# A change to a kernel

A Trainium2 kernel in raw Bass for eight cores. Each change is traced through the code before it is run; then its result is given, and at the end why.

## The inputs

From the reference program:

~~~python
D_MODEL = 1024
BATCH = 16
SEQ = 2048
DEPTH = 1
CHUNK = 64
MLSTM_HEADS = 4
MLSTM_HEAD_DIM = 256
MLSTM_DIM = MLSTM_HEADS * MLSTM_HEAD_DIM
FOX_HEADS = 16
FOX_HEAD_DIM = 64
FOX_DIM = FOX_HEADS * FOX_HEAD_DIM
Q_BLOCK = 128
FFN_DIM = 2816
CONV_WIDTH = 3
EPS = 1e-6
IN_SPLITS = (MLSTM_DIM, MLSTM_DIM, MLSTM_DIM, MLSTM_DIM, MLSTM_HEADS, MLSTM_HEADS,
             FOX_DIM, FOX_DIM, FOX_DIM, FOX_HEADS, D_MODEL, D_MODEL)
IN_COLS = sum(IN_SPLITS)
def setup_inputs(seed: int = 0) -> dict:
    key = jax.random.key(seed)
    ks = jax.random.split(key, 24)
    def nrm(k, shape, scale):
        return jax.random.normal(k, shape, jnp.float32) * scale
    L = DEPTH
    return {
        "x": nrm(ks[0], (BATCH, SEQ, D_MODEL), 1.0),
        "c": nrm(ks[1], (BATCH, D_MODEL), 1.0),
        "w_ada": nrm(ks[2], (L, D_MODEL, 6 * D_MODEL), 0.02),
        "b_ada": nrm(ks[3], (L, 6 * D_MODEL), 0.01),
        "norm1_w": 1.0 + nrm(ks[4], (L, D_MODEL), 0.02),
        "w_in": nrm(ks[5], (L, D_MODEL, IN_COLS), D_MODEL ** -0.5),
        "b_mlstm_i": nrm(ks[6], (L, MLSTM_HEADS), 0.1),
        "b_mlstm_f": jnp.linspace(3.0, 6.0, MLSTM_HEADS, dtype=jnp.float32) + nrm(ks[7], (L, MLSTM_HEADS), 0.1),
        "mlstm_norm_w": 1.0 + nrm(ks[8], (L, MLSTM_DIM), 0.02),
        "b_fox_f": jnp.linspace(1.0, 5.0, FOX_HEADS, dtype=jnp.float32) + nrm(ks[9], (L, FOX_HEADS), 0.1),
        "fox_q_norm_w": 1.0 + nrm(ks[10], (L, FOX_HEAD_DIM), 0.02),
        "fox_k_norm_w": 1.0 + nrm(ks[11], (L, FOX_HEAD_DIM), 0.02),
        "w_branch_mlstm": nrm(ks[12], (L, MLSTM_DIM, D_MODEL), MLSTM_DIM ** -0.5),
        "w_branch_fox": nrm(ks[13], (L, FOX_DIM, D_MODEL), FOX_DIM ** -0.5),
        "w_out": nrm(ks[14], (L, D_MODEL, D_MODEL), D_MODEL ** -0.5),
        "norm2_w": 1.0 + nrm(ks[15], (L, D_MODEL), 0.02),
        "w_up": nrm(ks[16], (L, D_MODEL, 2 * FFN_DIM), D_MODEL ** -0.5),
        "conv_w": nrm(ks[17], (L, CONV_WIDTH, 2 * FFN_DIM), CONV_WIDTH ** -0.5),
        "conv_b": nrm(ks[18], (L, 2 * FFN_DIM), 0.01),
        "w_down": nrm(ks[19], (L, FFN_DIM, D_MODEL), FFN_DIM ** -0.5),
    }
~~~

## The kernel

This version passes the check below. Parts that the changes do not touch are left out, as marked.

~~~python
import contextlib
import itertools
import numpy as np
import concourse.bass as bass
import concourse.mybir as mybir
from concourse.bass_utils import run_bass_kernel_spmd
F32 = mybir.dt.float32
BF16 = mybir.dt.bfloat16
AF = mybir.ActivationFunctionType
ALU = mybir.AluOpType
NCORES = 8
S = 2048
NB = 16
D = 1024
KC = 8
FF = 2816
NF = 22
# ... lines 18 to 20 left out
B2, H4, P8, J16 = range(2), range(4), range(8), range(NB)
NG = ("a", "b")
class Sig:
    def __init__(self, nc, st, name, keys):
        self.h = st.enter_context(nc.semaphore(name))
        self.at = {k: i + 1 for i, k in enumerate(keys)}
# ... lines 27 to 29 left out
class Landed:
    def __init__(self, nc, st, name, per=1):
        self.h = st.enter_context(nc.semaphore(name))
        self.per = per
    def nth(self, n):
        return 16 * self.per * n
def prod(*a):
    return list(itertools.product(*a))
def build_program():
# ... lines 39 to 62 left out
    w_in_v = w_in.rearrange("(k p) n -> p k n", p=128)
    w_ada_v = w_ada.rearrange("(k p) n -> p k n", p=128)
    w_bm_v = w_bm.rearrange("(k p) n -> p k n", p=128)
    w_bf_v = w_bf.rearrange("(k p) n -> p k n", p=128)
    w_out_v = w_out.rearrange("(k p) n -> p k n", p=128)
    w_up_v = w_up.rearrange("(k p) n -> p k n", p=128)
    w_down_v = w_down.rearrange("(k p) n -> p k n", p=128)
# ... lines 70 to 76 stand in the diff
        ident_f = SB(st0, "ident_f", [128, 128], F32)
        maskb = SB(st0, "maskb", [128, 128], BF16)
        mask01 = SB(st0, "mask01", [128, 128], F32)
        bdones = SB(st0, "bdones", [128, 128], BF16)
        sel = SB(st0, "sel", [4, 512], F32)
        tmpc = SB(st0, "tmpc", [128, 512], F32)
        mask4 = SB(st0, "mask4", [128, 512], F32)
        cT_sb = SB(st0, "cT_sb", [128, KC, 2], F32)
        sc = SB(st0, "sc", [128, KC, 2], BF16)
        badaT = SB(st0, "badaT", [128, 48], F32)
        n1w = SB(st0, "n1w", [128, KC], F32)
        n2w = SB(st0, "n2w", [128, KC], F32)
        mnw = SB(st0, "mnw", [128, KC], F32)
        bi = SB(st0, "bi", [4, 1], F32)
        nbf20 = SB(st0, "nbf20", [20, 1], F32)
        fqw_s = SB(st0, "fqw_s", [128, 1], F32)
        fkw_s = SB(st0, "fkw_s", [128, 1], F32)
        convw = SB(st0, "convw", [128, 44, 3], F32)
        convb = SB(st0, "convb", [128, 44], F32)
        adaT = SB(st0, "adaT", [128, 48, 2], F32)
        a1 = SB(st0, "a1", [128, KC, 2], F32)
        a2 = SB(st0, "a2", [128, KC, 2], F32)
        grow = SB(st0, "grow", [2, 2048], F32)
        hT = SB(st0, "hT", [128, KC, S], BF16)
# ... lines 101 to 173 left out
                t1 = [SB(st, f"t1{i}", [128, 512], F32) for i in range(2)]
                t2 = [SB(st, f"t2{i}", [128, 512], F32) for i in range(2)]
            with contextlib.ExitStack() as st:
                g1bc = SB(st, "g1bc", [128, D], F32)
                xr = [SB(st, f"xr{i}", [128, D], F32) for i in range(2)]
                x1 = [SB(st, f"x1{i}", [128, D], F32) for i in range(3)]
                xn["b"], junk["b"], stt["b"] = norm_bufs(st, "b")
# ... lines 181 to 195 stand in the diff
        w5src = {"bm": (w_bm_v, 0), "bf": (w_bf_v, 0), "ga": (w_in_v, O_GA), "gb": (w_in_v, O_GB)}
        def sig(name, keys):
            return Sig(nc, st0, name, keys)
        def landed(name, per=1):
            return Landed(nc, st0, name, per)
        s_stage = st0.enter_context(nc.semaphore("s_stage"))
# ... lines 202 to 211 left out
        nkeys = [(b, t, j) for b in B2 for t in NG for j in J16]
# ... lines 213 to 216 left out
        s_tp = sig("s_tp", [(*k, hf) for k in nkeys for hf in range(2)])
        s_evA = sig("s_evA", nkeys)
        s_evB = sig("s_evB", nkeys)
        s_pr2 = sig("s_pr2", prod(B2, J16, range(2)))
        s_x1m = sig("s_x1m", prod(B2, J16, range(2)))
        s_x1 = sig("s_x1", prod(B2, J16))
        s_gb = sig("s_gb", prod(B2, range(2), range(2)))
        s_gbc = sig("s_gbc", prod(B2, range(2), range(2)))
# ... lines 225 to 243 left out
        s_dt = sig("s_dt", prod(B2, H4, J16, "DE"))
# ... lines 245 to 250 left out
        s_upd = sig("s_upd", prod(B2, H4, J16, range(2)))
        s_o = sig("s_o", prod(B2, H4, J16))
        s_Cf = sig("s_Cf", prod(B2, H4, J16, range(2)))
        s_Cb = sig("s_Cb", prod(B2, H4, range(1, NB)))
        s_oS = sig("s_oS", prod(B2, H4, J16))
        s_ss = sig("s_ss", prod(B2, H4, J16))
        s_den = sig("s_den", prod(B2, H4, ("nd", "m1", "m2", "r", "v1", "v2", "fac")))
        s_var = sig("s_var", prod(B2, H4, ("ln", "exp")))
        s_hm = sig("s_hm", prod(B2, H4, J16))
        s_ht = sig("s_ht", prod(B2, H4, J16))
        s_hte = sig("s_hte", prod(B2, H4, J16))
# ... lines 262 to 283 left out
        s_hg = sig("s_hg", ct)
        l_w5 = {n: [landed(f"l_w5{n}{i}") for i in range(2)] for n in ("bm", "bf", "ga", "gb")}
        l_wot = landed("l_wot", 2)
        s_br = sig("s_br", [(*k, n) for k in ct for n in ("bm", "bf", "ga", "gb")])
        s_bs = sig("s_bs", [(*k, n) for k in ct for n in ("ga", "gb")])
        s_bt = sig("s_bt", [(*k, n) for k in ct for n in ("t1", "t2", "mg")])
# ... lines 290 to 308 stand in the diff
        def stage_end(e, n):
            e.drain().then_inc(s_stage, 1)
            e.wait_ge(s_stage, 5 * n)
        def stage_no(b, k):
            return 1 + 16 * b + k
        def pe_program(e):
            def group(out_ap, pairs, signal=None):
                n = len(pairs)
                for i, (l, r) in enumerate(pairs):
                    m = e.matmul(out_ap, lhsT=l, rhs=r, start=(i == 0), stop=(i == n - 1))
                if signal is not None:
                    m.then_inc(signal, 1)
                return m
            def transposes(b, t, j):
                s2 = j % 2
                e.wait_ge(s_xn.h, s_xn[b, t, j])
                for hf in range(2):
                    tb = 4 + 2 * hf + s2
                    if j >= 2:
                        ev = (s_evA, s_evB)[hf]
                        e.wait_ge(ev.h, ev[b, t, j - 2])
                    for c in range(4):
                        m = e.transpose(out=bkb(tb)[:, c * 128:(c + 1) * 128], in_=xn[t][s2][:, (4 * hf + c) * 128:(4 * hf + c + 1) * 128], identity=ident_bf[:])
                    m.then_inc(s_tp.h, 1)
            def gate_rows(b, g):
                for hf in range(2):
                    group(bk[6 + hf][:], [(sel[0:2, b * 128:(b + 1) * 128], grow[0:2, g * 1024 + hf * 512:g * 1024 + (hf + 1) * 512])], s_gb.h)
            def gates(b, w):
                n = 2 * b + (w == "f") + 1
                e.wait_ge(l_wi.h, l_wi.nth(n))
                e.wait_ge(l_wf.h, l_wf.nth(n))
                for t in range(4):
                    ts_ = slice(t * 512, (t + 1) * 512)
                    if t >= 2:
                        e.wait_ge(s_gev.h, s_gev[b, w, t - 2, "f"])
                    group(bk[t % 2][0:4, :], [(wi[w][:, k, :], hT[:, k, ts_]) for k in range(KC)], s_gmm.h)
                    group(bk[2 + t % 2][0:20, :], [(wf[w][:, k, :], hT[:, k, ts_]) for k in range(KC)], s_gmm.h)
# ... lines 346 to 354 left out
            def head(b, h):
                sl = h % 2
                n = 2 * b + h // 2 + 1
                for t5 in range(5):
                    c0, c1 = t5 * 512, min(S + 1, (t5 + 1) * 512)
                    if t5 >= 2:
                        e.wait_ge(s_Gbe.h, s_Gbe[b, h, t5 - 2])
                    group(bk[6 + t5 % 2][:, 0:c1 - c0], [(sel[0:4, h * 128:(h + 1) * 128], Grow[0:4, c0:c1])], s_Gb.h)
                pj = 0
                for w_, l_ in ((wq, "q"), (wk, "k")):
                    e.wait_ge(l_mw[l_][sl].h, l_mw[l_][sl].nth(n))
                    for c in range(2):
                        for t in range(4):
                            if pj >= 2:
                                e.wait_ge(s_mev.h, s_mev[b, h, pj - 2])
                            group(bk[4 + pj % 2][:], [(w_[sl][:, k, c * 128:(c + 1) * 128], hT[:, k, t * 512:(t + 1) * 512]) for k in range(KC)], s_mpj.h)
                            pj += 1
                e.wait_ge(l_mw["v"][sl].h, l_mw["v"][sl].nth(n))
                for j2 in range(NB // 2):
                    e.wait_ge(s_mev.h, s_mev[b, h, pj - 2])
                    for jj in range(2):
                        j = j2 * 2 + jj
                        m = group(bk[4 + pj % 2][:, jj * 256:(jj + 1) * 256], [(hT[:, k, j * 128:(j + 1) * 128], wv[sl][:, k, :]) for k in range(KC)])
# ... lines 378 to 380 left out
                for g4 in range(4):
# ... lines 382 to 385 left out
                    for jj in range(4):
                        j = g4 * 4 + jj
                        for c in range(2):
                            m = e.transpose(out=bkb(6 + g4 % 2)[:, jj * 256 + c * 128:jj * 256 + (c + 1) * 128], in_=kT[:, c, j * 128:(j + 1) * 128], identity=ident_bf[:])
                    m.then_inc(s_kt.h, 1)
                for g4 in range(4):
                    for jj in range(4):
                        js = slice((g4 * 4 + jj) * 128, (g4 * 4 + jj + 1) * 128)
                        m = group(bk[g4][:, jj * 128:(jj + 1) * 128], [(kT[:, c, js], qT[:, c, js]) for c in range(2)])
# ... lines 395 to 423 left out
            def fox(b):
# ... lines 425 to 430 left out
                def proj(p):
                    sl = p % 2
                    n = 4 * b + p // 2 + 1
                    for w_, l_ in ((wq2, "q"), (wk2, "k")):
                        e.wait_ge(l_fw[l_][sl].h, l_fw[l_][sl].nth(n))
                        for t in range(4):
                            k_ = (b, p, l_, t)
                            pb = 5 + cnt["pj"] % 2
# ... lines 439 to 442 left out
                            e.wait_ge(s_fsq.h, s_fsq[k_])
                            if s_fln[k_] > 1:
                                e.wait_ge(s_fln.h, s_fln[k_] - 1)
                            group(bk[7][:], [(bdones[:], sq[s_fsq[k_] % 2 - 1][:])], s_fss.h)
                    e.wait_ge(l_fw["v"][sl].h, l_fw["v"][sl].nth(n))
                    for g4 in range(4):
                        pb = 5 + cnt["pj"] % 2
# ... lines 450 to 456 left out
                def attend(p, hh):
# ... lines 458 to 463 left out
                    e.wait_ge(l_aug[s_][hh].h, l_aug[s_][hh].nth(n))
                    for g in range(4):
# ... lines 466 to 480 left out
                        def pv(i):
                            r = i - 4 * g
                            qo = 128 * r if r >= 0 else 0
                            k_ = (b, p, hh, g, i)
                            e.wait_ge(s_fp.h, s_fp[k_])
                            e.matmul(bk[ob][:, qo:512], lhsT=va[:, i, vlo:vlo + 128], rhs=pT[(s_fp[k_] - 1) % 4][:, qo:512], start=(i == 0), stop=(i == nkb - 1)).then_inc(s_fo.h, 1)
# ... lines 487 to 498 left out
            def o_gate(b):
                for c in range(KC):
                    half, cl = c // 4, (c % 4) * 128
                    if c % 4 == 0:
                        e.wait_ge(l_wo[half].h, l_wo[half].nth(b + 1))
                    for t in range(4):
# ... lines 505 to 507 left out
                        group(bk[n % 4][:], [(wo[half][:, k, cl:cl + 128], hT[:, k, t * 512:(t + 1) * 512]) for k in range(KC)], s_og.h)
            def branch(b):
                for c in range(KC):
                    c2, cl = c // 2, (c % 2) * 128
                    sl = c2 % 2
                    for t in range(4):
                        n5 = c * 4 + t
                        pb0 = (n5 % 2) * 4
                        ts_ = slice(t * 512, (t + 1) * 512)
                        for q, (nm, src) in enumerate((("bm", hmT), ("bf", hfT), ("ga", hT), ("gb", hT))):
                            if c % 2 == 0 and t == 0:
                                e.wait_ge(l_w5[nm][sl].h, l_w5[nm][sl].nth(2 * b + c2 // 2 + 1))
# ... lines 520 to 525 left out
                            group(bk[pb0 + q][:], [(w5[nm][sl][:, k, cl:cl + 128], src[:, k, ts_]) for k in range(KC)], s_br.h)
            def out_proj(b):
                def pre(j):
                    sl = j % 2
                    for hf in range(2):
                        if j >= 2:
                            e.wait_ge(s_x1m.h, s_x1m[b, j - 2, hf])
                        group(bk[2 * sl + hf][:], [(mgT[:, k, j * 128:(j + 1) * 128], wot[:, k, hf * 512:(hf + 1) * 512]) for k in range(KC)], s_pr2.h)
                gate_rows(b, 0)
                e.wait_ge(l_wot.h, l_wot.nth(b + 1))
                e.wait_ge(s_gbc.h, s_gbc[b, 0, 1])
# ... lines 537 to 541 left out
            def mlp(b):
                gate_rows(b, 1)
                for half in range(2):
                    for f in range(NF):
                        u_ = half * (NF // 2) + f // 2
                        sl, fl = u_ % 2, (f % 2) * 128
                        if f % 2 == 0:
# ... lines 549 to 572 stand in the diff
                e.wait_ge(l_wa[sl].h, l_wa[sl].nth(pc // 2 + 1))
                for ch in range(12):
                    gch = pc * 12 + ch
                    m = group(bk[0][:, gch * 2:gch * 2 + 2], [(wa[sl][:, k, ch * 128:(ch + 1) * 128], sc[:, k, :]) for k in range(KC)])
                if pc in (1, 3):
                    for hf in range(2):
                        m = group(bk[1 + (pc // 2) * 2 + hf][0:2, :], [(sc[:, k, :], wa[sl][:, k, 512 + hf * 512:1024 + hf * 512]) for k in range(KC)])
# ... lines 580 to 601 left out
        def act_program(e):
            def stats(b, t, j, x_ap):
# ... lines 604 to 608 left out
                e.activation(out=stt[t][s2][:, 1:2], in_=stt[t][s2][:, 0:1], func=AF.Ln, bias=EPS, scale=1.0 / D).then_inc(s_nln.h, 1)
                e.wait_ge(s_nln.h, s_nln[b, t, j])
                e.activation(out=stt[t][s2][:, 2:3], in_=stt[t][s2][:, 1:2], func=AF.Exp, scale=-0.5).then_inc(s_nst.h, 1)
            def evac(b, t, j, aX, sh0):
                e.wait_ge(s_tp.h, s_tp[b, t, j, 0])
                for c in range(4):
                    m = e.activation(out=hT[:, c, j * 128:(j + 1) * 128], in_=bkb(4 + j % 2)[:, c * 128:(c + 1) * 128], func=AF.Identity,
                                     bias=adaT[:, sh0 + c, b:b + 1], scale=aX[:, c, b:b + 1])
                m.then_inc(s_evA.h, 1)
            def gates(b, w):
                for t in range(4):
                    ts_ = slice(t * 512, (t + 1) * 512)
                    e.wait_ge(s_gmm.h, s_gmm[b, w, t, "i"])
                    e.activation(out=ipre[w][:, ts_], in_=bk[t % 2][0:4, :], func=AF.Identity, bias=bi[:, 0:1]).then_inc(s_gev.h, 1)
                    e.wait_ge(s_gmm.h, s_gmm[b, w, t, "f"])
                    e.activation(out=spl[w][:, ts_], in_=bk[2 + t % 2][0:20, :], func=AF.Exp, bias=nbf20[:, 0:1], scale=-1.0).then_inc(s_gev.h, 1)
                e.wait_ge(s_gev.h, s_gev[b, w, 3, "f"])
                e.activation(out=spl[w][:], in_=spl[w][:], func=AF.Ln, bias=1.0).then_inc(s_spl.h, 1)
            def head(b, h):
# ... lines 628 to 634 left out
                for dst, scl in ((qT, 1.0 / 16), (kT, 1.0)):
                    for c in range(2):
                        for t in range(4):
                            e.wait_ge(s_mpj.h, s_mpj[b, h, pj])
                            e.activation(out=dst[:, c, t * 512:(t + 1) * 512], in_=bk[4 + pj % 2][:], func=AF.Identity, scale=scl).then_inc(s_mev.h, 1)
# ... lines 640 to 642 left out
                for j2 in range(NB // 2):
                    e.wait_ge(s_mpj.h, s_mpj[b, h, pj])
                    e.activation(out=vA[:, j2 * 2:j2 * 2 + 2, 0:256], in_=bk[4 + pj % 2][:].rearrange("p (j c) -> p j c", c=256), func=AF.Identity).then_inc(s_mev.h, 1)
                    pj += 1
                for j in range(NB):
                    js = slice(j * 128, (j + 1) * 128)
                    jg = slice(1 + j * 128, 1 + (j + 1) * 128)
                    e.activation(out=DTa[:, js], in_=Gbc[:, jg], func=AF.Exp, bias=A_tm[:, j * 4 + h:j * 4 + h + 1], scale=-1.0).then_inc(s_dt.h, 1)
                    e.activation(out=Eba[:, js], in_=Gbc[:, jg], func=AF.Exp, bias=Gbc[:, j * 128:j * 128 + 1], scale=-1.0).then_inc(s_dt.h, 1)
                stage_end(e, stage_no(b, 3 + 2 * h))
                for j in range(NB):
                    s2 = j % 2
                    if j + 1 < NB:
# ... lines 656 to 660 left out
                        e.activation(out=Cb[1 - s2][:, :, 0:257], in_=Cf[:], func=AF.Identity).then_inc(s_Cb.h, 1)
# ... lines 662 to 666 left out
                e.activation(out=sta[:, VAR, :], in_=sta[:, VAR, :], func=AF.Ln, bias=EPS, scale=1.0 / 256).then_inc(s_var.h, 1)
                e.wait_ge(s_var.h, s_var[b, h, "ln"])
                e.activation(out=sta[:, VAR, :], in_=sta[:, VAR, :], func=AF.Exp, scale=-0.5).then_inc(s_var.h, 1)
                e.wait_ge(s_den.h, s_den[b, h, "fac"])
                for j in range(NB):
# ... lines 672 to 674 left out
                    e.activation(out=hmtm[s2][:], in_=oS[:, j, 0:256], func=AF.Identity, scale=sta[:, FAC, j:j + 1]).then_inc(s_hm.h, 1)
                stage_end(e, stage_no(b, 4 + 2 * h))
            def fox(b):
                def proj(p):
                    for l_ in "qk":
                        for t in range(4):
                            k_ = (b, p, l_, t)
                            i2 = (s_fsq[k_] - 1) % 2
                            pb = 5 + (s_fpj[b, p, l_, t] - 1) % 2
                            e.wait_ge(s_fpj.h, s_fpj[k_])
                            if s_fss[k_] > 2:
                                e.wait_ge(s_fss.h, s_fss[k_] - 2)
                            e.activation(out=sq[i2][:], in_=bk[pb][:], func=AF.Square).then_inc(s_fsq.h, 1)
                            e.wait_ge(s_fss.h, s_fss[k_])
                            if s_fst[k_] > 2:
                                e.wait_ge(s_fst.h, s_fst[k_] - 2)
                            e.activation(out=rs[i2][:], in_=bk[7][:], func=AF.Ln, bias=EPS, scale=1.0 / 64).then_inc(s_fln.h, 1)
                            e.wait_ge(s_fln.h, s_fln[k_])
                            e.activation(out=rs[i2][:], in_=rs[i2][:], func=AF.Exp, scale=-0.5).then_inc(s_frs.h, 1)
                    if p >= 2:
                        e.wait_ge(s_fo.h, s_fo[b, p - 2, 1, 3, 15])
                    for g4 in range(4):
                        e.wait_ge(s_fpj.h, s_fpj[b, p, "v", g4])
                        pv = bk[5 + (s_fpj[b, p, "v", g4] - 1) % 2][:].rearrange("p (j c) -> p j c", c=128)
                        e.activation(out=vaug[p % 2][:, g4 * 4:g4 * 4 + 4, 0:64], in_=pv[:, :, 0:64], func=AF.Identity)
                        e.activation(out=vaug[p % 2][:, g4 * 4:g4 * 4 + 4, 128:192], in_=pv[:, :, 64:128], func=AF.Identity).then_inc(s_fv.h, 1)
                def attend(p, hh):
                    for g, i in gi:
                        k_ = (b, p, hh, g, i)
                        qo = max(0, 128 * (i - 4 * g))
                        n = s_fs[k_]
# ... lines 706 to 723 left out
            def branch(b):
                for c in range(KC):
                    for t in range(4):
                        n5 = c * 4 + t
                        pb0 = (n5 % 2) * 4
                        for q, (nm, dst) in enumerate((("ga", sga), ("gb", sgb))):
                            e.wait_ge(s_br.h, s_br[b, c, t, nm])
                            if n5 >= 1:
# ... lines 732 to 773 stand in the diff
            for b in B2:
                for j in range(NB + 1):
                    if j < NB:
                        e.wait_ge(l_xs[j % 3].h, l_xs[j % 3].nth((5 + (j % 3 == 0)) * b + j // 3 + 1))
                        stats(b, "a", j, xs[j % 3][:])
                    if j >= 1:
# ... lines 780 to 802 left out
        def dve_program(e):
            def scale_x(b, t, j, x_ap):
# ... lines 805 to 808 left out
                e.tensor_scalar(out=xn[t][s2][:], in0=x_ap, scalar1=stt[t][s2][:, 2:3], scalar2=None, op0=ALU.mult).then_inc(s_xn.h, 1)
            def evac(b, t, j, aX, sh0):
                e.wait_ge(s_tp.h, s_tp[b, t, j, 1])
                for c in range(4, 8):
                    m = e.tensor_scalar(out=hT[:, c, j * 128:(j + 1) * 128], in0=bkb(6 + j % 2)[:, (c - 4) * 128:(c - 3) * 128],
                                        scalar1=aX[:, c, b:b + 1], scalar2=adaT[:, sh0 + c, b:b + 1], op0=ALU.mult, op1=ALU.add)
                m.then_inc(s_evB.h, 1)
            def gate_rows(b, g, gbc):
                for hf in range(2):
                    e.wait_ge(s_gb.h, s_gb[b, g, hf])
                    e.tensor_copy(out=gbc[:, hf * 512:(hf + 1) * 512], in_=bk[6 + hf][:]).then_inc(s_gbc.h, 1)
            def gates_m(b):
                e.wait_ge(s_spl.h, s_spl[b, "m"])
                e.tensor_tensor_scan(out=negF["m"][:], data0=spl["m"][:], data1=spl["m"][:], initial=0.0, op0=ALU.add, op1=ALU.max).then_inc(s_gd.h, 1)
                e.wait_ge(s_gd.h, s_gd[b, "mF"])
                e.tensor_tensor(out=Am[:], in0=ipre["m"][:], in1=negF["m"][0:4, :], op=ALU.add).then_inc(s_gd.h, 1)
# ... lines 825 to 833 left out
            def gates_f(b):
                e.wait_ge(s_spl.h, s_spl[b, "f"])
                e.tensor_tensor_scan(out=negF["f"][:], data0=spl["f"][:], data1=spl["f"][:], initial=0.0, op0=ALU.add, op1=ALU.max).then_inc(s_gd.h, 1)
# ... lines 837 to 846 left out
            def head(b, h):
                if h == 0:
                    e.memset(vA[:, :, 256:257], 1.0).then_inc(s_one.h, 1)
                for t5 in range(5):
                    c0, c1 = t5 * 512, min(S + 1, (t5 + 1) * 512)
                    e.wait_ge(s_Gb.h, s_Gb[b, h, t5])
                    e.tensor_copy(out=Gbc[:, c0:c1], in_=bk[6 + t5 % 2][:, 0:c1 - c0]).then_inc(s_Gbe.h, 1)
# ... lines 854 to 862 left out
                for g4 in range(4):
# ... lines 864 to 866 left out
                    e.tensor_tensor(out=tmpS[g4 % 2][:], in0=bk[g4][:], in1=DTa[:, gs], op=ALU.mult).then_inc(s_tmS.h, 1)
                    e.wait_ge(s_tmS.h, s_tmS[b, h, g4])
                    e.tensor_tensor(out=STb[:, gs], in0=tmpS[g4 % 2][:], in1=mask4[:], op=ALU.mult).then_inc(s_STb.h, 1)
# ... lines 870 to 882 left out
                for j in range(NB):
                    s2 = j % 2
                    for c in range(2):
# ... lines 886 to 889 left out
                        e.scalar_tensor_tensor(out=Cf[:, c, :], in0=Cf[:, c, :], scalar=sta[:, DCY, j:j + 1], in1=bk[4 + s2 * 2 + c][:, 0:257],
                                               op0=ALU.mult, op1=ALU.add).then_inc(s_Cf.h, 1)
# ... lines 892 to 895 left out
                e.tensor_scalar(out=sta[:, ND, :], in0=denv, scalar1=-1.0, scalar2=None, op0=ALU.mult).then_inc(s_den.h, 1)
# ... lines 897 to 904 left out
                e.tensor_tensor(out=sta[:, VAR, :], in0=sta[:, SS, :], in1=sta[:, RR, :], op=ALU.mult).then_inc(s_den.h, 1)
                e.wait_ge(s_den.h, s_den[b, h, "v1"])
                e.tensor_tensor(out=sta[:, VAR, :], in0=sta[:, VAR, :], in1=sta[:, RR, :], op=ALU.mult).then_inc(s_den.h, 1)
                e.wait_ge(s_var.h, s_var[b, h, "exp"])
                e.tensor_tensor(out=sta[:, FAC, :], in0=sta[:, VAR, :], in1=sta[:, RR, :], op=ALU.mult).then_inc(s_den.h, 1)
# ... lines 910 to 914 left out
            def fox(b):
# ... lines 916 to 927 left out
                def proj(p):
                    s_ = p % 2
                    for l_, aug, wcol in (("q", qaug, fqw_s), ("k", kaug, fkw_s)):
                        for t in range(4):
                            k_ = (b, p, l_, t)
                            i2 = (s_fsq[k_] - 1) % 2
                            pb = 5 + (s_fpj[k_] - 1) % 2
                            e.wait_ge(s_frs.h, s_frs[k_])
                            if p >= 2 and t == 0:
                                e.wait_ge(s_fo.h, s_fo[b, p - 2, 1, 3, 15])
                            for hh in range(2):
                                pr = slice(hh * 64, hh * 64 + 64)
                                m = e.scalar_tensor_tensor(out=aug[s_][hh][0:64, t * 512:(t + 1) * 512], in0=bk[pb][pr, :], scalar=wcol[pr, 0:1], in1=rs[i2][pr, :],
                                                           op0=ALU.mult, op1=ALU.mult)
                            m.then_inc(s_fst.h, 1)
                def norm_out(p, hh):
                    ol, dl = 64 * hh, 64 - 64 * hh
                    for g in range(4):
                        k_ = (b, p, hh, g)
                        n = s_fh[k_]
                        ob = 3 + (n - 1) % 2
                        rd = rden[g % 2]
                        e.wait_ge(s_fo.h, s_fo[(*k_, 4 * g + 3)])
                        e.reciprocal(out=rd[dl:dl + 64, :], in_=bk[ob][dl:dl + 64, :]).then_inc(s_frd.h, 1)
                        e.wait_ge(s_frd.h, s_frd[k_])
                        e.tensor_tensor(out=hfT[ol:ol + 64, p, g * 512:(g + 1) * 512], in0=bk[ob][ol:ol + 64, :], in1=rd[dl:dl + 64, :], op=ALU.mult).then_inc(s_fh.h, 1)
# ... lines 954 to 959 left out
            def o_gate(b):
                for c in range(KC):
                    for t in range(4):
                        n = c * 4 + t
                        e.wait_ge(s_sg.h, s_sg[b, c, t])
                        e.scalar_tensor_tensor(out=hmT[:, c, t * 512:(t + 1) * 512], in0=hmT[:, c, t * 512:(t + 1) * 512], scalar=mnw[:, c:c + 1], in1=sg[n % 2][:],
                                               op0=ALU.mult, op1=ALU.mult).then_inc(s_hg.h, 1)
            def branch(b):
                for c in range(KC):
                    for t in range(4):
# ... lines 970 to 972 left out
                        e.tensor_tensor(out=t1[i2][:], in0=bk[pb0][:], in1=sga[:], op=ALU.mult).then_inc(s_bt.h, 1)
                        e.wait_ge(s_bs.h, s_bs[b, c, t, "gb"])
                        e.tensor_tensor(out=t2[i2][:], in0=bk[pb0 + 1][:], in1=sgb[:], op=ALU.mult).then_inc(s_bt.h, 1)
                        e.wait_ge(s_bt.h, s_bt[b, c, t, "t2"])
                        e.tensor_tensor(out=mgT[:, c, t * 512:(t + 1) * 512], in0=t1[i2][:], in1=t2[i2][:], op=ALU.add).then_inc(s_bt.h, 1)
            def residual(b, j):
                sl, s3 = j % 2, j % 3
                n = 16 * b + j
                for hf in range(2):
                    cs = slice(hf * 512, (hf + 1) * 512)
                    e.wait_ge(s_pr2.h, s_pr2[b, j, hf])
                    if j >= 3 and hf == 0:
                        e.wait_ge(l_st1[s3].h, l_st1[s3].nth((5 + (s3 == 0)) * b + (j - 3) // 3 + 1))
                    e.tensor_tensor(out=x1[s3][:, cs], in0=bk[2 * sl + hf][:], in1=g1bc[:, cs], op=ALU.mult).then_inc(s_x1m.h, 1)
                e.wait_ge(l_xr[sl].h, l_xr[sl].nth(n // 2 + 1))
                e.wait_ge(s_x1m.h, s_x1m[b, j, 1])
# ... lines 989 to 1033 stand in the diff
            e.tensor_scalar(out=fqw_s[:], in0=fqw_s[:], scalar1=0.125, scalar2=None, op0=ALU.mult)
            e.wait_ge(s_ada.h, s_ada[3])
            psv = bk[0][:, 0:96].rearrange("p (c b) -> p c b", b=2)
            for b in B2:
                e.tensor_tensor(out=adaT[:, :, b], in0=psv[:, :, b], in1=badaT[:], op=ALU.add).then_inc(s_adaT.h, 1)
            e.wait_ge(s_adaT.h, s_adaT[1])
            for b in B2:
                e.scalar_tensor_tensor(out=a1[:, :, b], in0=adaT[:, 8:16, b], scalar=1.0, in1=n1w[:], op0=ALU.add, op1=ALU.mult)
                e.scalar_tensor_tensor(out=a2[:, :, b], in0=adaT[:, 32:40, b], scalar=1.0, in1=n2w[:], op0=ALU.add, op1=ALU.mult)
            e.wait_ge(l_bg.h, l_bg.nth(1))
            for i in range(4):
                e.tensor_tensor(out=grow[:, i * 512:(i + 1) * 512], in0=bk[1 + i][0:2, :], in1=bgate[:, i * 512:(i + 1) * 512], op=ALU.add)
            stage_end(e, 1)
            for b in B2:
# ... lines 1048 to 1066 left out
                e.wait_ge(s_gbc.h, s_gbc[b, 0, 1])
# ... lines 1068 to 1076 left out
        def pool_program(e):
# ... lines 1078 to 1089 left out
            e.tensor_scalar(out=maskb[:], in0=mask01[:], scalar1=-1.0, scalar2=30000.0, op0=ALU.add, op1=ALU.mult).then_inc(s_const.h, 1)
# ... lines 1091 to 1101 left out
            for b in B2:
# ... lines 1103 to 1131 left out
                for half in range(2):
                    load(wo[half][:], w_in_v[:, :, O_MO + 512 * half:O_MO + 512 * half + 512], l_wo[half])
                stage_end(e, stage_no(b, 13))
                for c2 in range(4):
                    for nm in ("bm", "bf", "ga", "gb"):
                        src, off = w5src[nm]
                        if c2 >= 2:
                            e.wait_ge(s_br.h, s_br[b, 2 * c2 - 3, 3, nm])
                        load(w5[nm][c2 % 2][:], src[:, :, off + 256 * c2:off + 256 * c2 + 256], l_w5[nm][c2 % 2])
# ... lines 1141 to 1160 stand in the diff
                            (fkw_s, fkw), (convw, convT), (convb, convbT)):
                e.dma_start(out=t_[:], in_=src).then_inc(l_small.h, 16)
            for r in range(2):
                e.dma_start(out=bgate[r:r + 1, 0:1024], in_=b_ada[2048:3072].rearrange("(o n) -> o n", o=1)).then_inc(l_bg.h, 16)
                e.dma_start(out=bgate[r:r + 1, 1024:2048], in_=b_ada[5120:6144].rearrange("(o n) -> o n", o=1)).then_inc(l_bg.h, 16)
            stage_end(e, 1)
            for b in B2:
# ... lines 1168 to 1185 left out
                for j in range(NB):
                    sl = j % 2
# ... lines 1188 to 1190 left out
                    e.dma_start(out=xr[sl][:], in_=x[b, j * 128:(j + 1) * 128, :]).then_inc(l_xr[sl].h, 16)
# ... lines 1192 to 1194 left out
                for i in range(3):
                    e.wait_ge(l_st1[i].h, l_st1[i].nth((5 + (i == 0)) * (b + 1)))
                stage_end(e, stage_no(b, 15))
                for j in range(NB):
                    sl = j % 2
                    n = 16 * b + j
                    if j >= 2:
                        e.wait_ge(s_ot.h, s_ot[b, j - 2])
                        e.dma_start(out=out[b, (j - 2) * 128:(j - 1) * 128, :], in_=ot[sl][:]).then_inc(l_so[sl].h, 16)
                    e.dma_start(out=xq[sl][:], in_=out[b, j * 128:(j + 1) * 128, :]).then_inc(l_xq[sl].h, 16)
                for j in (NB - 2, NB - 1):
                    e.wait_ge(s_ot.h, s_ot[b, j])
                    e.dma_start(out=out[b, j * 128:(j + 1) * 128, :], in_=ot[j % 2][:]).then_inc(l_so[j % 2].h, 16)
                for i in range(2):
                    e.wait_ge(l_so[i].h, l_so[i].nth(8 * (b + 1)))
# ... lines 1210 to 1262 left out
~~~

## The check

Each version is built for the chip and then run in the instruction-level simulator with its race detector on. The run must end, and the outputs must be finite and agree with the reference within bounds. A version can fail by a data race, a semaphore race, a deadlock, NaN or inf, wrong values, a read of memory that it has not written, or a refusal by the build. The simulator fills memory that was never written with NaN and refuses most reads of bytes that still belong to an earlier tile. The race detector takes semaphore waits and drains, with what follows from them, as order. Queue order serves between TensorE's matmuls and transposes, except in the row-tile case below; on another engine it does not order a compute instruction's write after an earlier compute instruction's read, whatever the distance. It also counts as data races, when nothing orders them, two engines on one PSUM bank and 32-partition quadrant, reads included; two matmuls from different row tiles of one tiling mode into one bank and quadrant; and two Pool instructions in which different Q7 cores both read or both write the same 16 partitions, the cores being counted from each operand's start partition. A wait on an engine's compute instruction covers its earlier compute instructions. Most reads of SBUF or PSUM bytes last written under another tensor's name are refused, padding included.

## Change 1, to the kernel above

~~~diff
--- before.py
+++ after.py
@@ -70,7 +70,8 @@
     with contextlib.ExitStack() as st0:
         def SB(st, name, shape, dt):
             return st.enter_context(nc.sbuf_tensor(name, list(shape), dt))
-        bk = [st0.enter_context(nc.psum_tensor(f"bk{i}", [128, 512], F32)) for i in range(8)]
+        bkp = [st0.enter_context(nc.psum_tensor(f"bkp{i}", [128, 1024], F32)) for i in range(4)]
+        bk = [bkp[i // 2][:, (i % 2) * 512:(i % 2 + 1) * 512] for i in range(8)]
         def bkb(i):
             return bk[i][:].bitcast(BF16)
         ident_bf = SB(st0, "ident_bf", [128, 128], BF16)
@@ -181,15 +182,16 @@
         st2.close()
         with contextlib.ExitStack() as st:
             wdn = SB(st, "wdn", [128, NF, D], BF16)
+            wug = [SB(st, f"wug{i}", [128, KC, 256], BF16) for i in range(2)]
+            wuv = [SB(st, f"wuv{i}", [128, KC, 256], BF16) for i in range(2)]
+            SB(st, "gap", [128, 3072], BF16)
             g2bc = SB(st, "g2bc", [128, D], F32)
             gT = SB(st, "gT", [128, NF, 1024], BF16)
-            wug = [SB(st, f"wug{i}", [128, KC, 256], BF16) for i in range(2)]
-            wuv = [SB(st, f"wuv{i}", [128, KC, 256], BF16) for i in range(2)]
-            ug = [SB(st, f"ug{i}", [128, 1026], F32) for i in range(2)]
-            uv = [SB(st, f"uv{i}", [128, 1026], F32) for i in range(2)]
-            cg = [SB(st, f"cg{i}", [128, 512], F32) for i in range(2)]
-            cv = [SB(st, f"cv{i}", [128, 512], F32) for i in range(2)]
+            cg = [SB(st, f"cg{i}", [128, 1024], F32) for i in range(2)]
+            cv = [SB(st, f"cv{i}", [128, 1024], F32) for i in range(2)]
             hal = SB(st, "hal", [128, 44, 2], F32)
+            hc = SB(st, "hc", [128, 44, 2], F32)
+            hx = SB(st, "hx", [128, 44], F32)
             xq = [SB(st, f"xq{i}", [128, D], F32) for i in range(2)]
             ot = [SB(st, f"ot{i}", [128, D], F32) for i in range(2)]
         WALL, DCY, EXA, SS, ND, MDEN, RR, VAR, FAC, TMP = range(10)
@@ -290,19 +292,16 @@
         l_wug = [landed(f"l_wug{i}") for i in range(2)]
         l_wuv = [landed(f"l_wuv{i}") for i in range(2)]
         l_wdn = landed("l_wdn", 6)
-        ft = prod(B2, range(2), range(NF), range(2))
-        s_hal0 = sig("s_hal0", B2)
+        ft = prod(B2, range(2), range(NF))
         s_up = sig("s_up", [(*k, n) for k in ft for n in "gv"])
-        s_halo = sig("s_halo", prod(B2, range(2), range(NF), "gv"))
-        s_u = sig("s_u", [(*k, n) for k in ft for n in "gv"])
         s_c = sig("s_c", [(*k, n) for k in ft for n in "gv"])
         s_t1 = sig("s_t1", [(*k, n) for k in ft for n in "gv"])
         s_t0 = sig("s_t0", [(*k, n) for k in ft for n in "gv"])
         s_sil = sig("s_sil", ft)
         s_gT = sig("s_gT", ft)
-        s_hals = sig("s_hals", prod(B2, range(2), range(NF), "gv"))
-        s_dn = sig("s_dn", prod(B2, J16, range(2)))
-        s_om = sig("s_om", prod(B2, J16, range(2)))
+        s_hc = sig("s_hc", prod(B2, ("w1", "x", "w", "c0")))
+        s_dn = sig("s_dn", prod(B2, J16))
+        s_om = sig("s_om", prod(B2, J16))
         s_ot = sig("s_ot", prod(B2, J16))
         l_xq = [landed(f"l_xq{i}") for i in range(2)]
         l_so = [landed(f"l_so{i}") for i in range(2)]
@@ -549,24 +548,33 @@
                             n = b * 11 + u_ // 2 + 1
                             e.wait_ge(l_wug[sl].h, l_wug[sl].nth(n))
                             e.wait_ge(l_wuv[sl].h, l_wuv[sl].nth(n))
-                        for tt in range(2):
-                            t = half * 2 + tt
-                            for q, (n, w_) in enumerate((("g", wug), ("v", wuv))):
-                                k_ = (b, half, f, tt, n)
-                                if (half, f) != (0, 0):
-                                    pf = (b, half, f - 1, tt, n) if f else (b, 0, NF - 1, tt, n)
-                                    e.wait_ge(s_c.h, s_c[pf])
-                                group(bk[2 * tt + q][:], [(w_[sl][:, k, fl:fl + 128], hT[:, k, t * 512:(t + 1) * 512]) for k in range(KC)], s_up.h)
+                        for q, (n, w_) in enumerate((("g", wug), ("v", wuv))):
+                            pr = 2 * (f % 2) + q
+                            if f >= 2:
+                                e.wait_ge(s_t0.h, s_t0[b, half, f - 2, n])
+                            elif half == 1:
+                                e.wait_ge(s_om.h, s_om[b, 4 + pr])
+                            elif pr == 3:
+                                e.wait_ge(s_gbc.h, s_gbc[b, 1, 1])
+                            for tt in range(2):
+                                t = half * 2 + tt
+                                m = group(bk[2 * pr + tt], [(w_[sl][:, k, fl:fl + 128], hT[:, k, t * 512:(t + 1) * 512]) for k in range(KC)])
+                            m.then_inc(s_up.h, 1)
                     if half == 0:
                         e.wait_ge(l_wdn.h, l_wdn.nth(b + 1))
-                        e.wait_ge(s_gbc.h, s_gbc[b, 1, 1])
-                    e.wait_ge(s_gT.h, s_gT[b, half, NF - 1, 1])
                     for jj in range(8):
                         j = half * 8 + jj
-                        for hf in range(2):
-                            if j >= 2:
-                                e.wait_ge(s_om.h, s_om[b, j - 2, hf])
-                            group(bk[4 + 2 * (jj % 2) + hf][:], [(gT[:, f, jj * 128:(jj + 1) * 128], wdn[:, f, hf * 512:(hf + 1) * 512]) for f in range(NF)], s_dn.h)
+                        pr = jj % 4
+                        if jj < 4:
+                            e.wait_ge(s_t0.h, s_t0[b, half, NF - 2 + pr // 2, "gv"[pr % 2]])
+                        else:
+                            e.wait_ge(s_om.h, s_om[b, j - 4])
+                        for f in range(NF):
+                            if jj == 0 and f in (0, NF - 2, NF - 1):
+                                e.wait_ge(s_gT.h, s_gT[b, half, f or NF - 3])
+                            for hf in range(2):
+                                m = e.matmul(bk[2 * pr + hf], lhsT=gT[:, f, jj * 128:(jj + 1) * 128], rhs=wdn[:, f, hf * 512:(hf + 1) * 512], start=(f == 0), stop=(f == NF - 1))
+                        m.then_inc(s_dn.h, 1)
             e.wait_ge(s_sc.h, 1)
             for pc in range(4):
                 sl = pc % 2
@@ -732,42 +740,23 @@
                                 e.wait_ge(s_bt.h, s_bt[b, (n5 - 1) // 4, (n5 - 1) % 4, ("t1", "t2")[q]])
                             e.activation(out=dst[:], in_=bk[pb0 + 2 + q][:], func=AF.Sigmoid).then_inc(s_bs.h, 1)
             def mlp(b):
-                e.wait_ge(s_hal0.h, s_hal0[b])
-                def silu(half, f, tt):
-                    k_ = (b, half, f, tt)
-                    e.wait_ge(s_t0.h, s_t0[(*k_, "g")])
-                    e.activation(out=cg[tt][:], in_=cg[tt][:], func=AF.Silu).then_inc(s_sil.h, 1)
-                pend = None
+                def first_tap(half, f, n, q, cbuf):
+                    w_ = f + q * NF
+                    e.wait_ge(s_up.h, s_up[b, half, f, n])
+                    if (half, f) >= (0, 2):
+                        pu = half * NF + f - 2
+                        e.wait_ge(s_gT.h, s_gT[b, pu // NF, pu % NF])
+                    e.activation(out=cbuf[f % 2][:], in_=bkp[2 * (f % 2) + q][:], func=AF.Identity, bias=convb[:, w_:w_ + 1], scale=convw[:, w_, 2:3]).then_inc(s_c.h, 1)
+                def silu(half, f):
+                    e.wait_ge(s_t0.h, s_t0[b, half, f, "g"])
+                    e.activation(out=cg[f % 2][:], in_=cg[f % 2][:], func=AF.Silu).then_inc(s_sil.h, 1)
                 for half in range(2):
                     for f in range(NF):
-                        us = f % 2
-                        for n, ubuf, hidx in (("g", ug[us], f), ("v", uv[us], 22 + f)):
-                            if half == 1:
-                                e.wait_ge(s_hals.h, s_hals[b, 0, f, n])
-                            nf = half * NF + f - 2
-                            if nf >= 0:
-                                e.wait_ge(s_t0.h, s_t0[b, nf // NF, nf % NF, 1, n])
-                                e.wait_ge(s_hals.h, s_hals[b, nf // NF, nf % NF, n])
-                            e.activation(out=ubuf[:, 0:2], in_=hal[:, hidx, :], func=AF.Identity).then_inc(s_halo.h, 1)
-                        for tt in range(2):
-                            k_ = (b, half, f, tt)
-                            u0 = 2 + tt * 512
-                            for n, q, ubuf, cbuf, widx in (("g", 0, ug[us], cg[tt], f), ("v", 1, uv[us], cv[tt], 22 + f)):
-                                pb = 2 * tt + q
-                                e.wait_ge(s_up.h, s_up[(*k_, n)])
-                                e.activation(out=ubuf[:, u0:u0 + 512], in_=bk[pb][:], func=AF.Identity).then_inc(s_u.h, 1)
-                                if (half, f) != (0, 0):
-                                    pf = (b, half, f - 1, tt) if f else (b, 0, NF - 1, tt)
-                                    e.wait_ge(s_gT.h, s_gT[pf])
-                                e.activation(out=cbuf[:], in_=bk[pb][:], func=AF.Identity, bias=convb[:, widx:widx + 1], scale=convw[:, widx, 2:3]).then_inc(s_c.h, 1)
-                            if pend is not None:
-                                silu(*pend)
-                            pend = (half, f, tt)
-                        for n, ubuf, hidx in (("g", ug[us], f), ("v", uv[us], 22 + f)):
-                            e.wait_ge(s_u.h, s_u[b, half, f, 1, n])
-                            e.activation(out=hal[:, hidx, :], in_=ubuf[:, 1024:1026], func=AF.Identity).then_inc(s_hals.h, 1)
-                    silu(*pend)
-                    pend = None
+                        first_tap(half, f, "g", 0, cg)
+                        if f >= 1:
+                            silu(half, f - 1)
+                        first_tap(half, f, "v", 1, cv)
+                    silu(half, NF - 1)
             e.wait_ge(l_small.h, l_small.nth(1))
             e.activation(out=sc[:], in_=cT_sb[:], func=AF.Silu).then_inc(s_sc.h, 1)
             stage_end(e, 1)
@@ -989,45 +978,46 @@
                 e.tensor_tensor(out=x1[s3][:], in0=x1[s3][:], in1=xr[sl][:], op=ALU.add).then_inc(s_x1.h, 1)
             def mlp(b):
                 gate_rows(b, 1, g2bc)
-                e.memset(hal[:], 0.0).then_inc(s_hal0.h, 1)
-                def gate_mul(half, f, tt):
-                    e.wait_ge(s_sil.h, s_sil[b, half, f, tt])
-                    e.wait_ge(s_t0.h, s_t0[b, half, f, tt, "v"])
-                    if half == 1 and f == 0 and tt == 0:
-                        e.wait_ge(s_dn.h, s_dn[b, 7, 1])
-                    e.tensor_tensor(out=gT[:, f, tt * 512:(tt + 1) * 512], in0=cg[tt][:], in1=cv[tt][:], op=ALU.mult).then_inc(s_gT.h, 1)
-                pend = None
+                def tap1(half, f, n, q, cbuf):
+                    w_, ps, c_ = f + q * NF, bkp[2 * (f % 2) + q], cbuf[f % 2]
+                    e.wait_ge(s_c.h, s_c[b, half, f, n])
+                    if half == 0:
+                        e.tensor_copy(out=hal[:, w_, :], in_=ps[:, 1022:1024])
+                    e.scalar_tensor_tensor(out=c_[:, 1:1024], in0=ps[:, 0:1023], scalar=convw[:, w_, 1:2], in1=c_[:, 1:1024],
+                                           op0=ALU.mult, op1=ALU.add).then_inc(s_t1.h, 1)
+                    if half == 1:
+                        e.tensor_tensor(out=c_[:, 0:1], in0=c_[:, 0:1], in1=hc[:, w_, 0:1], op=ALU.add)
+                def tap0(half, f, n, q, cbuf):
+                    w_, ps, c_ = f + q * NF, bkp[2 * (f % 2) + q], cbuf[f % 2]
+                    e.wait_ge(s_t1.h, s_t1[b, half, f, n])
+                    if half == 1:
+                        e.tensor_tensor(out=c_[:, 1:2], in0=c_[:, 1:2], in1=hc[:, w_, 1:2], op=ALU.add)
+                    e.scalar_tensor_tensor(out=c_[:, 2:1024], in0=ps[:, 0:1022], scalar=convw[:, w_, 0:1], in1=c_[:, 2:1024],
+                                           op0=ALU.mult, op1=ALU.add).then_inc(s_t0.h, 1)
                 for half in range(2):
+                    if half == 1:
+                        e.tensor_tensor(out=hc[:, :, 0], in0=hal[:, :, 1], in1=convw[:, :, 1], op=ALU.mult).then_inc(s_hc.h, 1)
+                        e.tensor_tensor(out=hx[:], in0=hal[:, :, 0], in1=convw[:, :, 0], op=ALU.mult).then_inc(s_hc.h, 1)
+                        e.tensor_tensor(out=hc[:, :, 1], in0=hal[:, :, 1], in1=convw[:, :, 0], op=ALU.mult).then_inc(s_hc.h, 1)
+                        e.wait_ge(s_hc.h, s_hc[b, "w"])
+                        e.tensor_tensor(out=hc[:, :, 0], in0=hc[:, :, 0], in1=hx[:], op=ALU.add).then_inc(s_hc.h, 1)
                     for f in range(NF):
-                        us = f % 2
-                        for tt in range(2):
-                            k_ = (b, half, f, tt)
-                            u0 = 2 + tt * 512
-                            for n, ubuf, cbuf, widx in (("g", ug[us], cg[tt], f), ("v", uv[us], cv[tt], 22 + f)):
-                                e.wait_ge(s_halo.h, s_halo[b, half, f, n])
-                                e.wait_ge(s_c.h, s_c[(*k_, n)])
-                                e.scalar_tensor_tensor(out=cbuf[:], in0=ubuf[:, u0 - 1:u0 + 511], scalar=convw[:, widx, 1:2], in1=cbuf[:],
-                                                       op0=ALU.mult, op1=ALU.add).then_inc(s_t1.h, 1)
-                                e.wait_ge(s_t1.h, s_t1[(*k_, n)])
-                                e.scalar_tensor_tensor(out=cbuf[:], in0=ubuf[:, u0 - 2:u0 + 510], scalar=convw[:, widx, 0:1], in1=cbuf[:],
-                                                       op0=ALU.mult, op1=ALU.add).then_inc(s_t0.h, 1)
-                            if pend is not None:
-                                gate_mul(*pend)
-                            pend = (half, f, tt)
-                    gate_mul(*pend)
-                    pend = None
+                        tap1(half, f, "g", 0, cg)
+                        if f >= 1:
+                            tap0(half, f - 1, "v", 1, cv)
+                        tap0(half, f, "g", 0, cg)
+                        tap1(half, f, "v", 1, cv)
+                    tap0(half, NF - 1, "v", 1, cv)
                     for jj in range(8):
                         j = half * 8 + jj
                         sl = jj % 2
                         n = 16 * b + j
-                        for hf in range(2):
-                            cs = slice(hf * 512, (hf + 1) * 512)
-                            e.wait_ge(s_dn.h, s_dn[b, j, hf])
-                            if n >= 2 and hf == 0:
-                                e.wait_ge(l_so[sl].h, l_so[sl].nth(n // 2))
-                            e.tensor_tensor(out=ot[sl][:, cs], in0=bk[4 + 2 * sl + hf][:], in1=g2bc[:, cs], op=ALU.mult).then_inc(s_om.h, 1)
+                        e.wait_ge(s_dn.h, s_dn[b, j])
+                        if n >= 2:
+                            e.wait_ge(l_so[sl].h, l_so[sl].nth(n // 2))
+                        e.tensor_tensor(out=ot[sl][:], in0=bkp[jj % 4][:], in1=g2bc[:], op=ALU.mult).then_inc(s_om.h, 1)
                         e.wait_ge(l_xq[sl].h, l_xq[sl].nth(n // 2 + 1))
-                        e.wait_ge(s_om.h, s_om[b, j, 1])
+                        e.wait_ge(s_om.h, s_om[b, j])
                         e.tensor_tensor(out=ot[sl][:], in0=ot[sl][:], in1=xq[sl][:], op=ALU.add).then_inc(s_ot.h, 1)
             e.wait_ge(l_small.h, l_small.nth(1))
             e.tensor_scalar(out=nbf20[:], in0=nbf20[:], scalar1=-1.0, scalar2=None, op0=ALU.mult)
@@ -1141,20 +1131,30 @@
                 for half in range(2):
                     load(wot[:, :, half * 512:(half + 1) * 512], w_out_v[:, :, half * 512:(half + 1) * 512], l_wot)
                 stage_end(e, stage_no(b, 14))
-                stage_end(e, stage_no(b, 15))
                 def ld_u(u):
                     f2, sl = u % (NF // 2), u % 2
                     if u >= 2:
                         pu = u - 2
-                        e.wait_ge(s_up.h, s_up[b, pu // 11, 2 * (pu % 11) + 1, 1, "v"])
+                        e.wait_ge(s_up.h, s_up[b, pu // 11, 2 * (pu % 11) + 1, "v"])
                     load(wug[sl][:], w_up_v[:, :, 256 * f2:256 * f2 + 256], l_wug[sl])
                     load(wuv[sl][:], w_up_v[:, :, FF + 256 * f2:FF + 256 * f2 + 256], l_wuv[sl])
+                def gate_mul(half, f):
+                    e.wait_ge(s_sil.h, s_sil[b, half, f])
+                    e.wait_ge(s_t0.h, s_t0[b, half, f, "v"])
+                    if half == 1 and f == 0:
+                        e.wait_ge(s_dn.h, s_dn[b, 7])
+                    e.tensor_tensor(out=gT[:, f, :], in0=cg[f % 2][:], in1=cv[f % 2][:], op=ALU.mult).then_inc(s_gT.h, 1)
                 ld_u(0)
+                ld_u(1)
                 for f4 in range(0, NF, 4):
                     n_ = min(4, NF - f4)
                     load(wdn[:, f4:f4 + n_, :], w_down_v[:, f4:f4 + n_, :], l_wdn)
-                for u in range(1, NF):
-                    ld_u(u)
+                stage_end(e, stage_no(b, 15))
+                for half in range(2):
+                    for f in range(NF):
+                        if f % 2 == 1 and (half, f) < (1, NF - 3):
+                            ld_u(half * 11 + f // 2 + 2)
+                        gate_mul(half, f)
                 stage_end(e, stage_no(b, 16))
         def sp_program(e):
             for t_, src in ((cT_sb, cT), (badaT, b_adaT), (n1w, n1wT), (n2w, n2wT), (mnw, mnwT), (bi, b_i), (nbf20, b_f20), (fqw_s, fqw),
~~~

### Trace

1. Hunks in order.
 - PSUM: eight one-bank tensors become four `bkp` of [128,1024] F32; `bk[i]` becomes a slice of one.
 - SBUF, MLP: `wug`/`wuv` move up behind `wdn`, `gap` is new, `ug`/`uv` go, `cg`/`cv` double, `hc` and `hx` are new.
 - Signals: `s_hal0`, `s_halo`, `s_u`, `s_hals` go; `s_hc` comes; `ft` loses `tt`; `s_dn`/`s_om` lose `hf`.
 - PE mlp: pairs `pr = 2 * (f % 2) + q`, new waits, down projection with `f` outside `hf`.
 - ACT mlp: one first tap of 1024 columns from PSUM, and silu one f late.
 - DVE mlp: taps read PSUM directly; the halo goes through `hal`, `hx`, `hc`; one evacuation per row block.
 - Pool: `gate_mul` moves here, and `ld_u(0)`, `ld_u(1)` and `wdn` load before stage 15 ends.

2. PSUM shape. 1024 F32 are 4 KiB, so four tensors fill the 16 KiB and each `bk[i]` is exactly one bank. Every matmul still writes 512 columns. The Trainium skill's advanced page says that one instruction may read several PSUM banks, which covers the 1024-column ACT and DVE reads. `bkb` now bitcasts a sliced view; the view is contiguous in its last dim and starts 4-byte aligned.

3. SBUF size in bytes. Before: 45056+4096+45056+16384+16416+8192+352+16384 = 151936. After: 45056+16384+6144+4096+45056+16384+352+352+176+16384 = 150384. The region shrinks.

4. Can the early loads hit live data? They write `wdn`, `wug`, `wuv`, the first 61440 bytes of the region, during stage 15, when `out_proj` reads `mgT`, `wot`, `g1bc`. The placement of `mgT` and `wot` is in lines left out, so no overlap can be shown. Stage 14's readers are finished by `stage_end(e, stage_no(b, 14))`, and all bytes land under their own names before PE waits on `l_wug`, `l_wuv`, `l_wdn`.

5. PE pairs. f=0 uses banks 0–3, f=1 banks 4–7. `gate_rows` used 6 and 7, and f=1 "v" (`pr == 3`) waits for `s_gbc[b, 1, 1]`. At f=2, g waits for `s_t0[b,0,0,"g"]`; tap0 waited for `s_t1`, whose tap waited for `s_c`, so the ACT read, the `hal` copy and both DVE taps are over. In half 1, f=0 and 1 wait for `s_om[b, 4 + pr]`, the last evacuation of pair pr (jj=4+pr). These bank reuses are ordered.

6. Down projection. jj=0..3 wait for `s_t0` of (20,g), (20,v), (21,g), (21,v), the last users of pairs 0..3; jj≥4 waits for `s_om[b, j - 4]`. At jj=0, f=0 the `gT` wait is `f or NF-3` = 19, then 20 and 21, so all rows are written before they are read. The two open groups are in different banks, so neither `start` clears the other's bits. The last matmul is f=21, hf=1, and its increment covers both banks.

7. ACT and Pool. `first_tap` at f=2 waits for `s_gT[b,0,0]` before overwriting `cg[0]`/`cv[0]`; half 1, f=0 gives pu=20, slot 0 again. `gate_mul` waits for silu and `s_t0` "v"; half 1, f=0 also waits for `s_dn[b, 7]` before `gT` is overwritten. Pool's operands are in SBUF and all start at partition 0, so each core keeps its own partitions.

8. Weight loads. Odd f loads u = half*11+f//2+2: 2 at f=1, 12 at (0,21), 13 at (1,1), 21 at (1,17); (1,19) is excluded by `(1, NF - 3)`. With u=0 and 1 that is 22. u=2 waits for `s_up[b,0,1,"v"]`, slot 0's last reader. `wdn` makes six loads, matching per=6.

9. Is there a cycle? At f=3 Pool waits for `s_up[3,v]`; PE needs `s_t0[1,v]`; DVE gives that in its f=2 trip after `s_c[2,g]`; ACT needs `s_gT[0]`, already given. silu(f-1) needs `s_t0[f-1,g]`, given in DVE's trip f-1. At the half boundary the down groups need `s_gT[0,21]`, which needs silu(0,21), issued after ACT's loop. No cycle. The `s_t0` order is 0g, 0v, 1g, …, 21v, the key order.

10. Convolution values. Column 0 of half 1 lacks w1·u[-1] + w0·u[-2], and column 1 lacks w0·u[-1]; `hc[:,:,0]` and `hc[:,:,1]` hold exactly these. Half 0 has zero halo and needs nothing. All 44 `hal` rows are written in half 0, and the wait on `s_t1[b,0,21,"v"]` in the last tap0 covers those copies before `hc` is formed.

11. The `hc` chain. DVE increments `s_hc` at w1 (1), x (2), w (3), waits for `s_hc[b, "w"]`, then issues `out=hc[:, :, 0], in0=hc[:, :, 0], in1=hx[:]` with increment "c0" (4; 8 for b=1). Who waits for c0? No printed line does. `tap1(1, 0, "g", 0, cg)` follows: it waits for `s_c[b,1,0,"g"]`, issues the scalar_tensor_tensor, then `in1=hc[:, w_, 0:1]` reads column 0 of `hc`, row 0, bytes that c0 writes.

12. Does the `s_c` wait imply c0? It follows from ACT's first tap, which needs `s_up[b,1,0,"g"]` and `s_gT[b,0,20]`. PE's group behind the former needs `s_om[b, 4]` and the down groups; all of that precedes c0 on DVE. Nothing leads back to c0. The Trainium skill's VectorE page says that the per-op drain does not make a same-engine read-after-write safe. It adds that one intervening DVE op removed the stale read on chip, and the scalar_tensor_tensor does stand between. The detector, however, takes waits and drains as order, and neither joins this write to this read. The suspicion stands, for both batches.

13. The next reads of `hc`: `tap0(1,0,"g")` waits for `s_t1[b,1,0,"g"]`, an increment later than c0, so it and everything after it are covered. `hc[:,:,1]` was covered by the "w" wait. Only the first column-0 add is bare.

14. Other DVE edges. The add to `c_[:, 0:1]` and the tap on columns 1:1024 are disjoint; tap0 waits for `s_t1` before touching 1:2 and 2:1024. `s_t0` comes after the column-0 add, so silu and `gate_mul` see it. `ot` waits for `l_so`, and the second add waits for `s_om[b, j]`.

15. Weighing. Values, banks, counts and progress close. The unordered pair in steps 11–12 is in the instruction order itself and is met in half 1 of the first batch on every schedule; the early loads of step 4 cannot be settled from the printed lines. The chief doubt is whether the detector accepts a read two instructions behind its writer on DVE. The forecast is a data race on `hc[:, 0, 0]`, between the "c0" add and the first column-0 add.

Verdict before the run: it fails with a data race (chance of passing: 22 in 100).

### Result

The version failed with a data race.

~~~text
RaceCondition: Single-core race (core 0)
READ(hc) without proper synchronization with prior op WRITE(hc) which is DVE instruction #1232, but this READ is only synchronized with DVE instructions through #1231.
Prior Instruction I-35030 : DVE TensorTensor out=[dt.float32@hc_set:[[88, 128], [2, 44]]] in=[dt.float32@hc_set:[[88, 128], [2, 44]], dt.float32@hx_set:[[44, 128], [1, 44]]] op=AluOpType.add  update:S[s_hc]++1
Current Instruction I-35033 : DVE TensorTensor out=[dt.float32@cg0_set:[[1024, 128], [1, 1]]] in=[dt.float32@cg0_set:[[1024, 128], [1, 1]], dt.float32@hc_set:[[88, 128], [1, 1]]] op=AluOpType.add 
~~~

## Trying a fix

Steps 11 to 13 found this fault: DVE #1232, I-35030, is the "c0" add, and I-35033 is the first column-0 add, reading `hc` while synchronized only through #1231. A wait for "c0" must separate them; right after its producer, it covers every later reader.

~~~diff
--- before.py
+++ after.py
@@ -1002,4 +1002,5 @@
                         e.wait_ge(s_hc.h, s_hc[b, "w"])
                         e.tensor_tensor(out=hc[:, :, 0], in0=hc[:, :, 0], in1=hx[:], op=ALU.add).then_inc(s_hc.h, 1)
+                        e.wait_ge(s_hc.h, s_hc[b, "c0"])
                     for f in range(NF):
                         tap1(half, f, "g", 0, cg)
~~~

The wait asks for 4 in the first batch and 8 in the second, which are the counts after each "c0" add, so both batches' column-0 reads are ordered. The add is already issued on DVE and needs no other engine, so no cycle arises. No space or increment changes. What remains is a fault in the rest of half 1 or in the second batch that the first one hid; that risk is modest. Chance of passing: 87 in 100.

The patched version passed the check.

The run confirms that, with the wait, the check finds no race in either batch, and the early loads that the forecast doubted pass too; the patched version was not run on a chip. The patch cures the fault and takes back no part of the change. It orders slightly more than the fault needs, since the scalar_tensor_tensor of the first `tap1` in half 1 now also waits for "c0". A wait directly before the first column-0 add would leave that instruction free.

## Why change 1 failed

The deciding rule comes from the check: the detector takes waits and drains as order, and program order between two DVE instructions is not enough for a read after a write. Before the change the halo was copied by ACT, and DVE waited on `s_halo` before its taps read it.

The Trainium skill's VectorE page supports the rule, but reports that one intervening DVE op removed the stale reads measured. The scalar_tensor_tensor stands between here, so a chip would likely read correctly.

The trace in hindsight. Steps 11 and 12 decided it: "c0" has no waiter, and the `s_c` wait does not lead back to it. One sentence of step 2 is false as written: not every matmul writes 512 columns, since `group(bk[0][:, gch * 2:gch * 2 + 2]` writes 2; what the step needs is that no matmul writes more than one bank, and the printed ones do not. The numbers hold: the byte sums 151936 and 150384, the 22 weight loads, the `s_gT` waits at 19, 20 and 21, and the `s_hc` values 4 and 8 all recount. Step 13's claim that only the first column-0 add is bare holds, since the next read of `hc` follows a wait on `s_t1`. One detail of step 4 is loosely false: `g1bc` is read in `residual` on DVE, not in `out_proj` on PE. Step 4 also rested on left-out lines; the patched version keeps those early loads and passed, so the check does not object to them. Step 15's doubt about a read two instructions behind its writer is settled for the detector.

To carry over. When a change computes a small table in a chain of DVE operations and reads it later on DVE, check that the last write, not only the earlier ones, has an explicit drain, or a wait on its own increment or a later compute instruction's, before the first read; an instruction in between does not count as order for the detector.
